# A change to a kernel

A Trainium2 kernel in raw Bass. Each change is traced through the code before it is run; then its result is given, and at the end why.

## The inputs

From the reference program:

~~~python
D_MODEL = 2048
BATCH = 1
SEQ = 256
DEPTH = 1
D_INNER_A = 3 * D_MODEL // 2
HEAD_DIM_A = 64
N_HEADS_A = D_INNER_A // HEAD_DIM_A
N_GROUPS_A = 8
HEADS_PER_GROUP = N_HEADS_A // N_GROUPS_A
D_STATE_A = 128
CONV_A = 4
CHUNK = 256
CONV_DIM_A = D_INNER_A + 2 * N_GROUPS_A * D_STATE_A
D_S5 = D_MODEL // 2
S5_GROUP = 16
N_GROUPS_S5 = D_S5 // S5_GROUP
S5_STATE = 64
D_FF = 256 * ((8 * D_MODEL // 3 + 255) // 256)
CONV_FFN = 3
EPS = 1e-6
DT_MIN = 1e-3
DT_MAX = 1e-1
EIG_MAX = -1e-4
IN_COLS = D_INNER_A + CONV_DIM_A + N_HEADS_A + D_S5 + 2 * D_MODEL
kernel_name = "hybrid_ssd_s5_gated_convffn"
~~~

The reference program's inputs, by name, type and shape:

~~~text
x: float32 [1, 256, 2048]
norm_mix_w: float32 [1, 2048]
w_in: float32 [1, 2048, 13360]
conv_a_w: float32 [1, 4, 5120]
conv_a_b: float32 [1, 5120]
dt_bias: float32 [1, 48]
a_log: float32 [1, 48]
d_a: float32 [1, 48]
norm_a_w: float32 [1, 3072]
w_proj_a: float32 [1, 3072, 2048]
s5_lam_re: float32 [1, 64, 64]
s5_lam_im: float32 [1, 64, 64]
s5_log_dt: float32 [1, 64]
s5_b_re: float32 [1, 64, 64, 16]
s5_b_im: float32 [1, 64, 64, 16]
s5_c_re: float32 [1, 64, 16, 64]
s5_c_im: float32 [1, 64, 16, 64]
s5_d: float32 [1, 1024]
w_s5_glu: float32 [1, 1024, 4096]
w_out: float32 [1, 2048, 2048]
norm_ffn_w: float32 [1, 2048]
w_up: float32 [1, 2048, 11264]
conv_ffn_w: float32 [1, 3, 11264]
conv_ffn_b: float32 [1, 11264]
w_down: float32 [1, 5632, 2048]
norm_final_w: float32 [2048]
~~~

## The kernel

This version passes the check below. Parts that the changes do not touch are left out, as marked.

~~~python
import math
from contextlib import ExitStack
import numpy as np
import concourse.bass as bass
from concourse import mybir
F32, F32R, I32 = mybir.dt.float32, mybir.dt.float32r, mybir.dt.int32
ALU, ACTF = mybir.AluOpType, mybir.ActivationFunctionType
ds = bass.ds
P = 128
L = 256
D_MODEL, D_INNER, D_S5, D_FF = 2048, 3072, 1024, 5632
HEADS, GROUPS = 48, 8
# ... lines 13 to 18 stand in the diff
RING = 4
UNIT = 4 * 256
ML = L + P
PHASES = {"u0": (1, 4, 1), "u": (3, 4, 3), "zx": (24, 4, 4), "bc": (8, 4, 4), "gate": (16, 4, 2),
          "proj": (8, 6, 2), "glu": (16, 2, 2), "out": (8, 4, 2), "up": (44, 4, 2), "down": (8, 11, 4)}
UNIT0, GROUP0, N_UNITS, N_ALL = {}, {}, 0, 0
for _n, (_g, _q, _b) in PHASES.items():
    UNIT0[_n], GROUP0[_n] = N_UNITS, N_ALL
    N_UNITS, N_ALL = N_UNITS + _g * _q, N_ALL + _g
PARM = {}
_at = 0
for _n, _w in (("norm_mix", 16), ("norm_ffn", 16), ("norm_final", 16), ("norm_a", 24), ("d_a", 24),
               ("conv_a_w", 160), ("conv_a_b", 40), ("conv_f_w", 264), ("conv_f_b", 88), ("s5_d", 8)):
    PARM[_n] = _at
# ... lines 33 to 37 left out
class Tally:
    def __init__(self, eng, sem):
        self.eng, self.sem, self.n, self.i, self.per, self.start = eng, sem, 0, None, 0, 0
    def enter(self, i, per, first=0):
        self.i, self.per, self.first, self.start = i, per, first, self.n
# ... lines 43 to 45 left out
    def begun(self, ins):
        ins.then_inc(self.sem, 1)
        self.n += 1
    def hold(self, but=0):
        n = self.n - but
        self.eng.wait_ge(self.sem, n if self.i is None else self.i * self.per + (n - self.first * self.per))
    def done(self, ins):
        self.begun(ins)
        self.hold()
def build_program(nc, a, out):
    ctx = ExitStack()
    with ctx:
        base = nc.sbuf_base + -nc.sbuf_base % 64
        room = nc.sbuf_usable_end - base
        K = 1024
        def at(name, shape, dt, off):
            size = 4 * math.prod(shape[1:])
            assert off + size <= room, (name, off, size, room)
            return nc.alloc_sbuf_tensor_at(name, shape, dt, offset=base + off)
# ... lines 65 to 83 left out
        st = [[at(f"st{r}{k}", [P, 2, L], F32, int(off * K)) for k, off in enumerate(pair)]
              for r, pair in enumerate(((136, 199), (180.5, 182.5), (184.5, 186.5), (188.5, 190.5)))]
# ... lines 86 to 92 left out
        s5in = at("s5in", [P, 3, S5T], F32, 125 * K)
        craw = at("craw", [P, 2, S5T, 16], F32, 112 * K)
        ctmp = at("ctmp", [P, 2, S5T, 16], F32, 116 * K)
        s5p = at("s5p", [P, 21, S5T], F32, 120 * K)
        s5i = at("s5i", [P, S5T], I32, 123 * K)
        iotai = at("iotai", [P, L], I32, 124 * K)
        xsq = at("xsq", [P, 4, 4, L], F32, 48 * K)
        wdt = at("wdt", [P, KT, 64], F32, 64 * K)
        W = 176 * K
        dec = [at(f"dec{k}", [P, HALF, ML], F32, W + k * 4608) for k in range(2)]
        xst = at("xst", [P, TPG, L], F32, W + 9216)
        xtok = at("xtok", [P, 2, HPG * 64], F32, W + 12288)
        cbm = at("cbm", [P, ML], F32, W + 15360)
        mask = at("mask", [P, ML], F32, W + 16896)
# ... lines 107 to 114 stand in the diff
        C = W + 21 * K
        hw = at("hw", [P, 2, L], F32, 189 * K)
        hsum = at("hsum", [P, 2, L], F32, C)
        tsum = at("tsum", [P, 2, L], F32, C + 2048)
        bst = at("bst", [P, L], F32, C + 2048)
        cpad = at("cpad", [P, 2, L + 4], F32, C + 4096)
        parm = at("parm", [P, N_PARM], F32, C + 6208)
        rs = at("rs", [P, L], F32, C + 8832)
        sq = at("sq", [P, 2, L], F32, 185 * K)
        sqacc = at("sqacc", [P, 2, L], F32, 187 * K)
        ones = at("ones", [P, P], F32, C + 9856)
        s5k = at("s5k", [P, 2, S5T], F32, C + 10368)
        dtp = at("dtp", [P, 3], F32, C + 10624)
        scr = nc.dram_tensor("decay_rows", (HEADS, L), F32).ap()
        psum = ctx.enter_context(nc.psum_tensor("psum", [P, 8, 512], F32))
        BU = [psum[:, 6:8, 0:L], psum[:, 4:6, L:2 * L]]
        YS5 = psum[:, 5, 0:L]
        CB, XP = psum[:, 4, 0:ML], [psum[:, 5, 0:ML], psum[:, 6, 0:ML]]
        YY = [psum[:, 7, 0:L], psum[:, 7, L:2 * L], psum[:, 4, 0:L]]
        NS, WARM = psum[:, 7, 0:L], psum[:, 6, 0:P]
        DTS = psum[:, 4, 0:L]
        DTT = psum[:, 5, ML:ML + 2 * HEADS].rearrange("p (s h) -> p s h", s=2)
        def sem(name):
            return ctx.enter_context(nc.semaphore(name))
        x_in, w_in, b_in = [[sem(f"{n}{k}") for k in range(4)] for n in ("x_in", "w_in", "b_in")]
        parm_in, s5_in, h_in, out_done, scr_w = map(sem, ("parm_in", "s5_in", "h_in", "out_done", "scr_w"))
        dec_in = [sem("dec_in0"), sem("dec_in1")]
        hi_ready, lo_ready, unit_used, hsum_ready, sum_ready = map(
            sem, ("hi_ready", "lo_ready", "unit_used", "hsum_ready", "sum_ready"))
        dve_step, act_step, pool_step, const_ready = map(sem, ("dve_step", "act_step", "pool_step", "const_ready"))
        c_in, parm_rest, b0_in = sem("c_in"), sem("parm_rest"), sem("b0_in")
        xsq_sum, xwhi_ready, xwlo_ready, hw_ready, hwhi_ready, hwlo_ready = map(
            sem, ("xsq_sum", "xwhi_ready", "xwlo_ready", "hw_ready", "hwhi_ready", "hwlo_ready"))
        xsq_ready, sq_ready, sqacc_ready, ns_ready, rs_ready, v_ready, vhi_ready, vlo_ready = map(
# ... lines 149 to 155 stand in the diff
            sem, ("ubs_ready", "ncz_ready", "bu_used", "modulus_ready", "ubx_in", "ubx0_in"))
        th_ready, sincos, bu_ready, ang_ready, tab_ready, x5_ready, y5_ready, cz_ready, y5_out, y5_gelu, y5_hi, y5_lo = map(
            sem, ("th_ready", "sincos", "bu_ready", "ang_ready", "tab_ready", "x5_ready", "y5_ready", "cz_ready",
                  "y5_out", "y5_gelu", "y5_hi", "y5_lo"))
        tap_ready = sem("tap_ready")
        z_done, conv_done, xbc_done, staged, cb_ready, xp_ready, scan_ready, exp_ready, m_ready, y_ready = map(
            sem, ("z_done", "conv_done", "xbc_done", "staged", "cb_ready", "xp_ready", "scan_ready", "exp_ready",
                  "m_ready", "y_ready"))
        ns_free, late_sum, late_h = map(sem, ("ns_free", "late_sum", "late_h"))
        ysum_ready, yz_ready, ysq_ready, yns_ready, yrs_ready, yv_ready, yhi_ready, ylo_ready = map(
            sem, ("ysum_ready", "yz_ready", "ysq_ready", "yns_ready", "yrs_ready", "yv_ready", "yhi_ready", "ylo_ready"))
        ga_sig, gb_sig, glu_sig, m_sum, m_hi, m_lo, conv2_done, silu2_done, f_sum, f_hi, f_lo = map(
            sem, ("ga_sig", "gb_sig", "glu_sig", "m_sum", "m_hi", "m_lo", "conv2_done", "silu2_done", "f_sum",
                  "f_hi", "f_lo"))
        block = ctx.enter_context(nc.Block())
        def col(name, n):
            return parm[:, ds(n + PARM[name], 1)]
        def sums(g, half):
            b = 2 * (g % 2)
            return psum[:, b:b + 2, half * L:half * L + L]
        @block.sync
        def _(sp):
            for c in range(4):
                sp.dma_start(xin[:, 4 * c:4 * c + 4, :], a["x"][:, 4 * c:4 * c + 4, :]).then_inc(x_in[c], 16)
                if c == 0:
                    sp.dma_start(parm[:, 0:KT], a["parm"][:, 0:KT]).then_inc(parm_in, 16)
                sp.dma_start(raw[:, c, :], a["w_u"][c]).then_inc(w_in[c], 16)
                if c == 1:
                    sp.dma_start(s5in[:, :, :], a["s5_lam"]).then_inc(s5_in, 16)
# ... lines 185 to 191 stand in the diff
                    sp.dma_start(parm[:, KT:], a["parm"][:, KT:]).then_inc(parm_rest, 16)
                    sp.dma_start(craw[:, :, :, :], a["s5_c"]).then_inc(c_in, 16)
                    sp.wait_ge(u_ready, 1)
                    sp.wait_ge(vlo_ready, 1)
                    for to, frm in ((0, 64), (64, 0)):
                        sp.dma_start(ubx0[to:to + 64, :], ub[frm:frm + 64, 0, :]).then_inc(ubx0_in, 16)
                with sp.Fori(0, groups // per) as i:
                    for j in range(per * quads):
                        n = UNIT0[name] + j
                        sp.wait_ge(lo_ready, i * (per * quads) + (n - RING + 1))
                        first = 4 if name == "u" else 0
                        sp.dma_start(raw[:, n % RING, :],
                                     a["w_" + name][ds(i * (per * quads) + (first + j), 1), :, :]
# ... lines 205 to 211 stand in the diff
                                sp.dma_start(bz[row:row + 16, k, 64 * g:64 * g + 64],
                                             a["s5_b"][2 * r + g, :, k, :]).then_inc(b0_in, 16)
            for c in range(8):
                sp.wait_ge(v_ready, 4 + c + 1)
                sp.dma_start(out[:, 2 * c:2 * c + 2, :], vn[:, 2 * c:2 * c + 2, :]).then_inc(out_done, 16)
            sp.wait_ge(out_done, 128)
        @block.gpsimd
        def _(pool):
# ... lines 220 to 225 stand in the diff
                    for g in range(2):
                        row = 32 * at_r + 16 * g
                        pool.dma_start(bz[row:row + 16, k, 64 * g:64 * g + 64],
                                       a["s5_b"][ds(blk * 8 + (2 * r + g), 1), :, k, :]
                                       .rearrange("o c n -> (o c) n")).then_inc(b_in[r], 16)
            def swap_u(blk):
                for to, frm in ((0, 64), (64, 0)):
                    pool.dma_start(ubx[to:to + 64, :], ub[frm:frm + 64, ds(blk, 1), :]
                                   .rearrange("p o n -> p (o n)")).then_inc(ubx_in, 16)
            def load_decay(g, half):
                rows = scr[ds(g * HPG + half * HALF, HALF), :]
                for lo, off in ((0, 0), (P, L)):
                    pool.dma_start(dec[half][:, :, off:off + L - lo],
                                   rows[:, lo:L].rearrange("(o h) n -> o h n", o=1).to_broadcast([P, HALF, L - lo])
                                   ).then_inc(dec_in[half], 16)
            nc.gpsimd.memset(cz[:, :, :, :], 0.0).then_inc(const_ready, 1)
            nc.gpsimd.memset(ncz[:, :, :], 0.0).then_inc(const_ready, 1)
            nc.gpsimd.memset(cpad[:, :, :], 0.0).then_inc(const_ready, 1)
            nc.gpsimd.iota(iotai[:, :], pattern=[[1, L]], base=0, channel_multiplier=0).then_inc(const_ready, 1)
            step.done(nc.gpsimd.memset(ident[:, :], 0.0))
            nc.gpsimd.affine_select(out=ident[:, :], in_=ident[:, :], compare_op=ALU.not_equal, fill=1.0, base=0,
                                    pattern=[[-1, P]], channel_multiplier=1).then_inc(const_ready, 1)
            for m, keep in ((mask, ALU.is_gt), (mask_in, ALU.is_ge)):
                step.done(nc.gpsimd.memset(m[:, :], 1.0))
                for off, width in ((0, L), (L, P)):
                    nc.gpsimd.affine_select(out=m[:, off:off + width], in_=m[:, off:off + width], compare_op=keep,
                                            fill=0.0, base=0, pattern=[[1, width]],
                                            channel_multiplier=-1).then_inc(const_ready, 1)
            def both(to, x, c, y, op0, op1):
                step.done(G.tensor_scalar(s5p[:, 20, :], x, c, None, op0))
                step.done(G.tensor_tensor(to, s5p[:, 20, :], y, op1))
            def horner(to, x, coefs):
                step.done(G.tensor_scalar(to, x, coefs[0], None, ALU.mult))
                for c in coefs[1:]:
                    both(to, to, c, x, ALU.add, ALU.mult)
            def mul(to, x, y, op=ALU.mult):
                step.done(G.tensor_tensor(to, x, y, op))
# ... lines 263 to 269 stand in the diff
            mul(s[15], lam_im, lam_im)
            G.tensor_tensor(s[14], s[14], s[15], ALU.add).then_inc(s5_square, 1)
            step.done(G.tensor_scalar(s[1], s5in[:, 2, :], -87.0, 88.0, ALU.max, ALU.min))
            step.done(G.tensor_scalar(s[2], s[1], LOG2E, MAGIC, ALU.mult, ALU.add))
            step.done(G.tensor_scalar(s[2], s[2], MAGIC, None, ALU.subtract))
            both(s[1], s[2], -LN2_HI, s[1], ALU.mult, ALU.add)
            both(s[1], s[2], -LN2_LO, s[1], ALU.mult, ALU.add)
            horner(s[3], s[1], [1.0 / math.factorial(k) for k in range(7, 0, -1)])
            step.done(G.tensor_scalar(s5i[:, :], s[2], 127.0, 8388608.0, ALU.add, ALU.mult))
            both(s[4], s[3], 1.0, s5i[:, :].bitcast(F32), ALU.add, ALU.mult)
            mul(s[6], lam_im, s[4])
            step.done(G.tensor_scalar(s[6], s[6], 1.0 / (2 * math.pi), None, ALU.mult))
            step.done(G.tensor_scalar(s[7], s[6], MAGIC, None, ALU.add))
            step.done(G.tensor_scalar(s[7], s[7], MAGIC, None, ALU.subtract))
            mul(s[6], s[6], s[7], ALU.subtract)
            G.tensor_scalar(angle, s[6], 0.5, -0.5, ALU.min, ALU.max).then_inc(th_ready, 1)
            mul(s[5], s[0], s[4])
            step.done(G.tensor_scalar(s[5], s[5], -88.0, 1.0 / 256, ALU.max, ALU.mult))
            horner(s[8], s[5], [1.0 / math.factorial(k) for k in range(6, 0, -1)])
            for _ in range(8):
                both(s[8], s[8], 2.0, s[8], ALU.add, ALU.mult)
            G.tensor_scalar(modulus, s[8], 1.0, None, ALU.add).then_inc(modulus_ready, 1)
# ... lines 292 to 294 left out
            mul(s[12], modulus, s[11])
            mul(s[12], s[8], s[12], ALU.subtract)
            mul(s[13], modulus, s[9])
            pool.wait_ge(s5_inv, 1)
            mul(s[16], s[12], s[0])
            mul(s[17], s[13], lam_im)
            mul(s[16], s[16], s[17], ALU.add)
            mul(s[16], s[16], s[15])
            mul(s[18], s[13], s[0])
            mul(s[19], s[12], lam_im)
            mul(s[18], s[18], s[19], ALU.subtract)
            mul(s[18], s[18], s[15])
# ... lines 307 to 309 left out
            pool.wait_ge(c_in, 16)
            mul(t0, cr, wide(16))
            mul(t1, ci, wide(18))
            mul(cfold[:, 0], t0, t1, ALU.subtract)
            mul(t0, cr, wide(18))
            mul(t1, ci, wide(16))
            step.done(G.tensor_scalar(t0, t0, -1.0, None, ALU.mult))
            G.tensor_tensor(cfold[:, 1], t0, t1, ALU.subtract).then_inc(s5p_ready, 1)
            def fill_c(blk):
                for g in range(2):
                    rows, at_g = slice(64 * g, 64 * g + 64), slice(16 * g, 16 * g + 16)
                    G.tensor_copy(cz[rows, :, :, at_g], cfold[rows, :, ds(blk * 4, 4), :]
                                  .rearrange("p c r n -> p r c n")).then_inc(cz_ready, 1)
                    pool.wait_ge(cz_ready, blk * 2 + (g + 1))
# ... lines 324 to 330 stand in the diff
                pool.wait_ge(bu_ready, i * 2 + 2)
                G.tensor_copy(ubs[:, :], ub[:, ds(i + 1, 1), :].rearrange("p o n -> p (o n)")).then_inc(ubs_ready, 1)
# ... lines 333 to 347 stand in the diff
                step.done(G.tensor_scalar(series, series, 1.0 / k, None, ALU.add))
# ... lines 349 to 363 stand in the diff
            with pool.Fori(0, GROUPS - 1) as i:
                for half in range(2):
                    pool.wait_ge(y_ready, i * 2 + (half + 1))
                    load_decay(i + 1, half)
            pool.wait_ge(unit_used, UNIT0["out"])
            pool.dma_start(h[:, :, :], a["x"]).then_inc(h_in, 16)
            for n in range(2):
                pool.wait_ge(ns_ready, n + 1)
                pool.wait_ge(sum_ready, GROUP0["out" if n == 0 else "down"])
                nc.gpsimd.memset(sqacc[:, :, :], 0.0).then_inc(sqacc_ready, 1)
                with pool.Fori(0, 8 - n) as i:
                    pool.wait_ge(sqacc_ready, i + (9 * n + 1))
                    pool.wait_ge(sq_ready, i + (8 * n + 1))
                    nc.gpsimd.tensor_tensor(sqacc[:, :, :], sqacc[:, :, :], sq[:, :, :],
                                            ALU.add).then_inc(sqacc_ready, 1)
        @block.scalar
        def _(act):
            step = Tally(act, act_step)
            fn = nc.scalar.activation
            def split_hi(n, ahead=0):
# ... lines 384 to 387 left out
                fn(whi[:, s, :], raw[:, s, :], ACTF.Copy).then_inc(hi_ready, 1)
            def take_hsum(g, end, gi=0, ui=0):
# ... lines 390 to 392 left out
                fn(hsum[:, :, :], sums(g, 1), ACTF.Copy).then_inc(hsum_ready, 1)
            def root(count, to, nth):
                fn(rs[:, :], NS, ACTF.Ln, bias=EPS, scale=1.0 / count).then_inc(ns_free, 1)
                act.wait_ge(ns_free, nth)
                fn(rs[:, :], rs[:, :], ACTF.Exp, scale=-0.5).then_inc(to, 1)
# ... lines 398 to 408 left out
            act.wait_ge(const_ready, 1)
            fn(rs[:, 0:1], ones[:, 0:1], ACTF.Copy)
            act.wait_ge(parm_in, 16)
            for c in range(4):
                weighed_hi(c)
                split_hi(c)
            for c in range(3):
                squares(c)
                split_hi(4 + c)
            squares(3)
            split_hi(7)
            take_hsum(0, 4)
            def group_hsum(name, i, r):
                _, per, quads, u0, g0 = phase(name)
                take_hsum(g0 + r, u0 + (r + 1) * quads, i * per, i * (per * quads))
# ... lines 424 to 441 stand in the diff
                        fn(s5p[:, 10, :], s5k[:, 0, :], ACTF.Sin, scale=TWO_PI / 2).then_inc(sincos, 1)
                    if r >= 2 and j == 0:
                        group_hsum("u", 0, r - 2)
                    if j == 1:
                        normed_hi(r - 1)
                    if r == 3 and j == 2:
                        normed_hi(3)
            act.wait_ge(parm_rest, 16)
            def angles(tile):
                f = s5k[:, 0, ds(tile, 1)]
                step.begun(fn(ang[:, 0, :], iota[:, :], ACTF.Identity, scale=f))
                step.done(fn(ang[:, 1, :], iota[:, :], ACTF.Identity, scale=f, bias=0.25))
                fn(angm[:, :, :], ang[:, :, :], ACTF.Identity, bias=MAGIC).then_inc(angm_ready, 1)
            def sines(k, count):
# ... lines 456 to 488 left out
            def minus_c(blk, start):
# ... lines 490 to 493 left out
                for g in range(2):
                    rows = slice(64 * g, 64 * g + 64)
                    fn(ncz[rows, :, 16 * g:16 * g + 16], cfold[rows, 0, ds(blk * 4, 4), :], ACTF.Copy,
# ... lines 497 to 520 left out
            act.wait_ge(u_ready, 1)
            fn(ubs[:, :], ub[:, 0, :], ACTF.Copy).then_inc(ubs_ready, 1)
            act.wait_ge(iota_ready, 1)
# ... lines 524 to 535 left out
            def group_hi(g):
                act.wait_ge(yv_ready, g + 1)
                fn(y_hl[:, ds(g * TPG, TPG), 0:L], zx[:, ds(g * TPG, TPG), 1, :], ACTF.Copy).then_inc(yhi_ready, 1)
            def gate_turn(i, prev):
# ... lines 540 to 542 left out
                def decay(half):
                    act.wait_ge(scan_ready, i * 2 + (half + 1))
                    fn(dec[half][:, :, :], dec[half][:, :, :], ACTF.Exp).then_inc(exp_ready, 1)
                def stage():
                    fn(bst[:, :], bc[:, ds(i, 1), 0, :].rearrange("p o n -> p (o n)"), ACTF.Copy).then_inc(staged, 1)
                    fn(xst[:, :, :], zx[:, ds(i * TPG, TPG), 1, :], ACTF.Copy).then_inc(staged, 1)
# ... lines 549 to 586 left out
            def proj_turn(i):
                _, per, quads, u0, g0 = phase("proj")
                start = isinstance(i, int)
                for r in range(per):
# ... lines 591 to 604 left out
                    if start and r == 1:
                        act.wait_ge(y5_gelu, 1)
                        act.wait_ge(ylo_ready, 8)
                        fn(yb_hl[:, :, 0:L], ub[:, :, :], ACTF.Copy).then_inc(y5_hi, 1)
# ... lines 609 to 611 left out
            def glu_sigmoid(g):
                act.wait_ge(sum_ready, g + (GROUP0["glu"] + 1))
                fn(tsum[:, 1, :], tsum[:, 1, :], ACTF.Sigmoid).then_inc(glu_sig, 1)
            def merged_hi(g):
                act.wait_ge(m_sum, g + 1)
                fn(act16[:, ds(g, 1), 0:L], gates[:, ds(g, 1), :], ACTF.Copy).then_inc(m_hi, 1)
# ... lines 618 to 635 left out
            def weighed_h_hi(g):
                act.wait_ge(hw_ready, g + 1)
                act.nop(nofuse=True)
                fn(nw[:, ds(g * 2, 2), 0:L], hw[:, :, :], ACTF.Copy).then_inc(hwhi_ready, 1)
            def residual_phase(name, n, i, r, prev=None, last=False):
# ... lines 641 to 647 left out
                if last and r == per - 1:
                    act.wait_ge(sqacc_ready, 17)
                    for t in range(2):
                        act.wait_ge(late_h, t + 1)
                        fn(sq[:, t, :], h[:, KT - 2 + t, :], ACTF.Square).then_inc(sq_ready, 1)
                        if t == 0:
                            fn(tsum[:, 0, 0:1], ones[:, 0:1], ACTF.Ln)
# ... lines 655 to 665 left out
            def ff_silu(g):
                act.wait_ge(conv2_done, g + 1)
                fn(tsum[:, 0, :], tsum[:, 0, :], ACTF.Silu).then_inc(silu2_done, 1)
            def ff_hi(g, skip=0):
                act.wait_ge(f_sum, g + 1)
                fn(ff[:, ds(g + skip, 1), 0:L], tsum[:, 0:1, :], ACTF.Copy).then_inc(f_hi, 1)
# ... lines 672 to 701 left out
        def _(dve):
# ... lines 703 to 708 left out
            def add_halves(to, g, gi=0):
                dve.wait_ge(hsum_ready, gi + (g + 1))
                V.tensor_tensor(to, sums(g, 0), hsum[:, :, :], ALU.add).then_inc(sum_ready, 1)
            def wide_rs(n):
                return rs[:, :].rearrange("p (o n) -> p o n", o=1).to_broadcast([P, n, L])
            def horner(to, x, coefs):
                step.done(V.tensor_scalar(to, x, coefs[0], None, ALU.mult))
                for c in coefs[1:]:
                    step.done(V.scalar_tensor_tensor(to, to, c, x, ALU.add, ALU.mult))
            def mul(to, x, y, op=ALU.mult):
                step.done(V.tensor_tensor(to, x, y, op))
            def weighed_lo(c):
                dve.wait_ge(xwhi_ready, c + 1)
                for k in range(4 * c, 4 * c + 4):
                    ins = V.scalar_tensor_tensor(nw[:, k, L:2 * L], xin[:, k, :], col("norm_mix", k), nw[:, k, 0:L],
                                                 ALU.mult, ALU.subtract)
                ins.then_inc(xwlo_ready, 1)
            dve.wait_ge(parm_in, 16)
            for c in range(4):
                weighed_lo(c)
                split_lo(c)
            split_lo(4)
            dve.wait_ge(wdt_in, 64)
            V.tensor_tensor(wdt[:, :, :], wdt[:, :, :], parm[:, 0:KT].rearrange("p (k o) -> p k o", o=1)
                            .to_broadcast([P, KT, 64]), ALU.mult).then_inc(wdt_ready, 1)
            split_lo(5)
            dve.wait_ge(xsq_ready, 3)
            mul(xsq[:, 1], xsq[:, 1], xsq[:, 2], ALU.add)
            split_lo(6)
            dve.wait_ge(xsq_ready, 4)
            V.tensor_tensor(xsq[:, 1], xsq[:, 1], xsq[:, 3], ALU.add).then_inc(xsq_sum, 1)
# ... lines 740 to 755 stand in the diff
                                                 ALU.mult, ALU.mult)
                ins.then_inc(v_ready, 1)
            def normed_lo(c):
                dve.wait_ge(vhi_ready, c + 1)
                k = slice(4 * c, 4 * c + 4)
                V.tensor_tensor(act16[:, k, L:2 * L], xin[:, k, :], act16[:, k, 0:L], ALU.subtract).then_inc(vlo_ready, 1)
            def u_group(r):
                return GROUP0["u"] + r - 1 if r else GROUP0["u0"]
            def u_sums(r):
                add_halves(ub[:, 2 * r:2 * r + 2, :], u_group(r))
            def u_scaled(r):
                dve.wait_ge(sum_ready, u_group(r) + 1)
                to = ub[:, 2 * r:2 * r + 2, :]
                V.tensor_tensor(to, to, wide_rs(2), ALU.mult).then_inc(u_ready, 1)
# ... lines 770 to 777 stand in the diff
            lo(5)
            normed(0)
            lo(6)
            normed_lo(0)
            lo(7)
            normed(1)
            lo(8)
            dt_inverse()
            dve.wait_ge(s5_square, 1)
            V.reciprocal(s5p[:, 15, :], s5p[:, 14, :]).then_inc(s5_inv, 1)
            u_sums(1)
            lo(9)
            normed_lo(1)
            u_scaled(1)
            lo(10)
            normed(2)
            lo(11)
            lo(12)
            u_sums(2)
            normed(3)
            lo(13)
            normed_lo(2)
            u_scaled(2)
            lo(14)
            normed_lo(3)
            lo(15)
# ... lines 804 to 818 left out
            def s5_inputs():
                step.hold()
                V.tensor_tensor(sx[:, 0, :], rot1[:, 0, :], rot2[:, 1, :], ALU.add).then_inc(bu_used, 1)
                step.begun(V.tensor_tensor(sx[:, 1, :], rot1[:, 1, :], rot2[:, 0, :], ALU.subtract))
            def s5_scan(tile):
                step.hold()
                m = s5k[:, 1, ds(tile, 1)].to_broadcast([P, L])
                for k in range(2):
                    step.begun(V.tensor_tensor_scan(sx[:, k, :], m, sx[:, k, :], 0.0, ALU.mult, ALU.add))
# ... lines 828 to 831 left out
            def conv_pair(to, tile, taps, w, b, ready, tap_done=False):
                for k in range(taps - (2 if tap_done else 1), -1, -1):
                    off = 3 - (taps - 1) + k
                    for t in range(2):
                        src, q = cpad[:, t, off:off + L], tile + t
                        if k == taps - 1:
                            ins = V.tensor_scalar(to[t], src, col(w, q * taps + k), col(b, q), ALU.mult, ALU.add)
                        else:
                            if not (tap_done and k == taps - 2):
                                step.hold(but=1)
                            ins = V.scalar_tensor_tensor(to[t], src, col(w, q * taps + k), to[t], ALU.mult, ALU.add)
# ... lines 843 to 845 left out
            def s5_out(blk):
                dve.wait_ge(y5_ready, blk + 1)
                to = ub[:, ds(blk, 1), :].rearrange("p o n -> p (o n)")
                V.scalar_tensor_tensor(to, to, col("s5_d", blk), YS5, ALU.mult, ALU.add).then_inc(y5_out, 1)
# ... lines 850 to 878 left out
            def mixer_turn(name, i, blk, prev):
                _, per, quads, u0, g0 = phase(name)
                start = prev[0] == "u"
                for r in range(per):
                    def lo(j):
# ... lines 884 to 887 left out
                    lo(0)
# ... lines 889 to 891 left out
                    lo(1)
                    group_conv(*before)
                    s5_scan(tile)
                    lo(2)
# ... lines 896 to 901 left out
                    lo(3)
# ... lines 903 to 912 left out
            def group_norm(g):
                dve.wait_ge(yrs_ready, g + 1)
                for k in range(TPG):
                    x = zx[:, ds(g * TPG + k, 1), 1, :].rearrange("p o n -> p (o n)")
                    ins = V.scalar_tensor_tensor(x, x, col("norm_a", g * TPG + k), rs[:, :], ALU.mult, ALU.mult)
# ... lines 918 to 923 left out
            def gate_turn(i, prev):
                _, per, quads, u0, g0 = phase("gate")
                def lo(j):
                    split_lo(u0 + j + RING, i * 8)
                def scan(half):
                    dve.wait_ge(dec_in[half], i * 32 + 32)
                    for k in range(HALF):
                        ins = V.tensor_tensor_scan(dec[half][:, k, :], dec[half][:, k, :], mask[:, :], 0.0,
                                                   ALU.add, ALU.mult)
                    ins.then_inc(scan_ready, 1)
                def blocks(half):
                    dve.wait_ge(exp_ready, i * 2 + (half + 1))
                    V.tensor_tensor(dec[half][:, :, :], dec[half][:, :, :],
                                    cbm[:, :].rearrange("p (o n) -> p o n", o=1).to_broadcast([P, HALF, ML]),
                                    ALU.mult).then_inc(m_ready, 1)
                def tokens():
# ... lines 940 to 942 left out
                    if prev is None:
                        step.done(V.tensor_copy(dtt[:, :, :], DTT))
                    for k in range(2):
                        ins = V.tensor_tensor(
# ... lines 947 to 950 left out
                    step.done(ins)
                if prev is None:
                    lo(0)
# ... lines 954 to 957 left out
                    lo(1)
                    lo(2)
                    scan(1)
                    lo(3)
# ... lines 962 to 965 left out
                else:
                    scan(0)
                    lo(0)
# ... lines 969 to 972 left out
                    lo(1)
                    lo(2)
                    group_norm(prev)
                    add_halves(gates[:, ds(i * 4, 2), :], g0, i * 2)
                    lo(3)
                    group_lo(prev)
                lo(4)
                lo(5)
# ... lines 981 to 984 left out
                for k in range(TPG):
                    x = zx[:, ds(i * TPG + k, 1), 1, :].rearrange("p o n -> p (o n)")
                    ins = V.scalar_tensor_tensor(x, x, col("d_a", i * TPG + k), YY[k], ALU.mult, ALU.add)
                step.done(ins)
                q = ds(i * TPG, TPG)
                V.tensor_tensor(zx[:, q, 1, :], zx[:, q, 1, :], zx[:, q, 0, :], ALU.mult).then_inc(yz_ready, 1)
                lo(6)
                dve.wait_ge(ysq_ready, i + 1)
                t = [zx[:, ds(i * TPG + k, 1), 0, :].rearrange("p o n -> p (o n)") for k in range(TPG)]
                mul(t[0], t[0], t[1], ALU.add)
                V.tensor_tensor(t[0], t[0], t[2], ALU.add).then_inc(ysum_ready, 1)
                lo(7)
# ... lines 997 to 1002 left out
            def proj_turn(i):
                _, per, quads, u0, g0 = phase("proj")
                start = isinstance(i, int)
                for r in range(per):
# ... lines 1007 to 1012 left out
                    add_halves(tsum[:, :, :], g0 + r, i * per)
# ... lines 1014 to 1016 left out
                    mul(to, tsum[:, :, :], to)
# ... lines 1018 to 1024 left out
            def merge(g):
                gb, ga = gates[:, ds(g + 16, 1), :], gates[:, ds(g, 1), :]
                dve.wait_ge(glu_sig, g + 1)
                mul(tsum[:, 0, :], tsum[:, 0, :], tsum[:, 1, :])
                mul(tsum[:, 0:1, :], tsum[:, 0:1, :], gb)
                V.tensor_tensor(ga, ga, tsum[:, 0:1, :], ALU.add).then_inc(m_sum, 1)
# ... lines 1031 to 1034 left out
            def glu_turn(i, r, prev):
# ... lines 1036 to 1042 left out
                add_halves(tsum[:, :, :], g0 + r, i * 2)
# ... lines 1044 to 1068 left out
            def late_adds(t):
                g, k = GROUP0["down"] + 7, KT - 2 + t
                dve.wait_ge(late_sum, t + 1)
                mul(h[:, k, :], sums(g, 0)[:, t, :], h[:, k, :], ALU.add)
                V.tensor_tensor(h[:, k, :], sums(g, 1)[:, t, :], h[:, k, :], ALU.add).then_inc(late_h, 1)
                dve.wait_ge(late_h, t + 1)
                step.begun(V.tensor_scalar(vn[:, k, :], h[:, k, :], col("norm_final", k), None, ALU.mult))
            def residual_phase(name, i, r, prev=None, last=False):
# ... lines 1077 to 1095 left out
                mul(hg, hg, hsum[:, :, :], ALU.add)
                V.tensor_tensor(hg, sums(g0 + r, 0), hg, ALU.add).then_inc(sum_ready, 1)
# ... lines 1098 to 1106 left out
            def ff_product(g):
                dve.wait_ge(silu2_done, g + 1)
                V.tensor_tensor(tsum[:, 0, :], tsum[:, 0, :], tsum[:, 1, :], ALU.mult).then_inc(f_sum, 1)
            def ff_lo(g, skip=0):
                dve.wait_ge(f_hi, g + 1)
                to = ff[:, ds(g + skip, 1), :]
                V.tensor_tensor(to[:, :, L:2 * L], tsum[:, 0:1, :], to[:, :, 0:L], ALU.subtract).then_inc(f_lo, 1)
                dve.wait_ge(f_lo, g + 1)
            def up_turn(i, r, prev, skip=0):
# ... lines 1116 to 1125 left out
                mul(cpad[:, :, 3:3 + L], cpad[:, :, 3:3 + L], wide_rs(2))
                conv_pair([tsum[:, t, :] for t in range(2)], i * 4 + 2 * r, 3, "conv_f_w", "conv_f_b", conv2_done)
# ... lines 1128 to 1148 left out
            for c in range(8):
                k = slice(2 * c, 2 * c + 2)
                V.tensor_tensor(vn[:, k, :], vn[:, k, :], wide_rs(2), ALU.mult).then_inc(v_ready, 1)
        @block.tensor
        def _(pe):
            mm = nc.tensor.matmul
            def unit(name, r, q, act, i=0):
# ... lines 1156 to 1161 left out
                for k in range(4):
# ... lines 1163 to 1166 left out
                    def cols(t):
                        return slice(k * L + t * P, k * L + t * P + P)
                    for t in tiles:
                        mm(psum[:, b + t, :], whi[:, s, cols(t)], x, start=first, stop=False)
                    for t in tiles:
                        ins = mm(psum[:, b + t, L:2 * L], wlo[:, s, cols(t)], x[:, 0:L], start=False, stop=last)
                ins.then_inc(unit_used, 1)
            def ones_sum(parts):
                for k, x in enumerate(parts):
                    ins = mm(NS, ones[:, :], x, start=k == 0, stop=k == len(parts) - 1)
                return ins
            pe.wait_ge(const_ready, 1)
            for k in range(24):
                mm(WARM, ones[:, :], ones[:, :], start=True, stop=True)
            for q in range(4):
                pe.wait_ge(xwlo_ready, q + 1)
                unit("u0", 0, q, nw)
            pe.wait_ge(wdt_ready, 1)
            for k in range(KT):
                ins = mm(DTS[64 * (k % 2):64 * (k % 2) + 64], wdt[:, k, :], xin[:, k, :], start=k < 2, stop=k >= KT - 2)
            ins.then_inc(dts_ready, 1)
            pe.wait_ge(xsq_ready, 1)
            for k in range(4):
                mm(NS, ones[:, :], xsq[:, 0, k, :], start=k == 0, stop=False)
            pe.wait_ge(xsq_sum, 1)
            for k in range(4):
                ins = mm(NS, ones[:, :], xsq[:, 1, k, :], start=False, stop=k == 3)
            ins.then_inc(ns_ready, 1)
# ... lines 1195 to 1201 stand in the diff
                if not (first and r == 0):
                    pe.wait_ge(bu_used, blk * 4 + r)
                if first:
                    pe.wait_ge(b0_in, 256)
                for j in () if first else (r, r + 1):
                    pe.wait_ge(b_in[j], blk * 64)
                if first:
                    pe.wait_ge(ubx0_in, 32)
                else:
                    pe.wait_ge(ubx_in, blk * 32)
                for k, u in enumerate((ubs, ubx0 if first else ubx)):
                    for j in (r, r + 1):
                        rows = slice(32 * (j ^ 2 * k), 32 * (j ^ 2 * k) + 32)
                        ins = mm(BU[j % 2][:, k, :], bz[rows, k, :], u[rows, :], start=True, stop=True)
# ... lines 1216 to 1243 left out
            def gate_turn(i, prev):
                def heads(half):
                    pe.wait_ge(m_ready, i * 2 + (half + 1))
                    for k in range(HALF):
                        hd = half * HALF + k
                        y = YY[hd // 2][64 * (hd % 2):64 * (hd % 2) + 64]
                        x = slice(64 * hd, 64 * hd + 64)
                        mm(y, xtok[:, 0, x], dec[half][:, k, 0:L], start=True, stop=False)
                        ins = mm(y[:, P:L], xtok[:, 1, x], dec[half][:, k, L:ML], start=False, stop=True)
                    ins.then_inc(y_ready, 1)
                unit("gate", 0, 0, act16, i)
                if prev is not None:
                    unit("gate", 0, 1, act16, i)
                    group_squares(prev)
                else:
                    unit("gate", 0, 1, act16, i)
                    unit("gate", 0, 2, act16, i)
                    s5_products(7)
                    unit("gate", 0, 3, act16, i)
                    pe.wait_ge(y5_out, 8)
                pe.wait_ge(staged, i * 2 + 2)
                c = bc[:, ds(i, 1), 1, :].rearrange("p o n -> p (o n)")
                mm(CB[:, 0:L], bst[:, 0:P], c, start=True, stop=True)
                mm(CB[:, L:ML], bst[:, P:L], c[:, P:L], start=True, stop=True).then_inc(cb_ready, 1)
# ... lines 1268 to 1274 stand in the diff
                ins.then_inc(xp_ready, 1)
                if prev is not None:
                    unit("gate", 0, 2, act16, i)
                    unit("gate", 0, 3, act16, i)
                unit("gate", 1, 0, act16, i)
                if prev is None:
                    for q in range(1, 4):
                        unit("gate", 1, q, act16, i)
                else:
                    pe.wait_ge(ns_free, i + 1)
                heads(0)
                heads(1)
                if prev is not None:
                    for q in range(1, 4):
# ... lines 1289 to 1292 left out
            def late_tile(t):
                _, quads, per = PHASES["down"]
                b = 2 * ((GROUP0["down"] + 2 * per - 1) % 2) + t
                for q in (quads - 2, quads - 1):
# ... lines 1297 to 1300 left out
                    for k in range(4):
                        x, w = ff[:, 4 * q + k + KT, :], slice(k * L + t * P, k * L + t * P + P)
                        mm(psum[:, b, :], whi[:, s, w], x, start=False, stop=False)
                        ins = mm(psum[:, b, L:2 * L], wlo[:, s, w], x[:, 0:L], start=False,
# ... lines 1305 to 1334 left out
            for k in range(4):
                if k >= 2:
                    pe.wait_ge(sq_ready, 14 + k)
                ins = mm(NS, ones[:, :], (sqacc if k < 2 else sq)[:, k % 2, :], start=k == 0, stop=k == 3)
            ins.then_inc(ns_ready, 1)
    return nc
def _units(w):
    rows, cols = w.shape
    w = w.reshape(rows // 512, 4, P, cols // 256, 256).transpose(3, 0, 2, 1, 4)
# ... lines 1344 to 1352 left out
def kernel(**inputs):
# ... lines 1354 to 1357 left out
    cut = np.cumsum([0, D_INNER, D_INNER, 1024, 1024, HEADS, D_S5, 2 * D_MODEL])
# ... lines 1359 to 1366 left out
    a = {
# ... lines 1368 to 1372 left out
        "dtp": np.ascontiguousarray(np.stack([v["dt_bias"][0], v["a_log"][0]], axis=1)),
# ... lines 1374 to 1392 left out
~~~

## The check

Each version is built for the chip and then run in the instruction-level simulator with its race detector on. The run must end, and the outputs must be finite and agree with the reference within bounds. A version can fail by a data race, a semaphore race, a deadlock, NaN or inf, wrong values, a read of memory that it has not written, or a refusal by the build. The simulator fills memory that was never written with NaN and refuses most reads of bytes that still belong to an earlier tile.

## Change 1, to the kernel above

~~~diff
--- before.py
+++ after.py
@@ -13,6 +13,7 @@
 HPG = HEADS // GROUPS
 HALF = HPG // 2
 TPG = D_INNER // GROUPS // P
+DT = 64 + HEADS
 EPS, EIG_MAX = 1e-6, -1e-4
 KT = D_MODEL // P
 S5T = 32
@@ -107,8 +108,8 @@
         mask_in = at("mask_in", [P, ML], F32, W + 18432)
         ident = at("ident", [P, P], F32, W + 19968)
         dtt = at("dtt", [P, 2, HEADS], F32, W + 20480)
-        dtx, dte, dtd = (at(n, [P, L], F32, k * K) for n, k in (("dtx", 126), ("dte", 127), ("dtd", 124)))
-        dtw = at("dtw", [P, 3, L], F32, 152 * K)
+        dtx, dte, dtd = (at(n, [P, P], F32, 126 * K + k * 512) for k, n in enumerate(("dtx", "dte", "dtd")))
+        dtw = at("dtw", [P, 3, P], F32, 152 * K)
         ncz = at("ncz", [P, 4, 32], F32, W + 20864)
         ubx0 = at("ubx0", [P, L], F32, 155 * K)
         ubx = at("ubx", [P, L], F32, W)
@@ -149,7 +150,8 @@
             sem, ("xsq_ready", "sq_ready", "sqacc_ready", "ns_ready", "rs_ready", "v_ready", "vhi_ready", "vlo_ready"))
         dtp_in, dt_in, dt_exp, dt_row, dt_inv = map(
             sem, ("dtp_in", "dt_in", "dt_exp", "dt_row", "dt_inv"))
-        wdt_in, wdt_ready, dts_ready, dt_half = map(sem, ("wdt_in", "wdt_ready", "dts_ready", "dt_half"))
+        wdt_in, wdt_ready, dts_ready, dt_half, dt_sum, dt_scaled = map(
+            sem, ("wdt_in", "wdt_ready", "dts_ready", "dt_half", "dt_sum", "dt_scaled"))
         s5_square, s5_inv, s5p_ready, u_ready, iota_ready, angm_ready = map(
             sem, ("s5_square", "s5_inv", "s5p_ready", "u_ready", "iota_ready", "angm_ready"))
         ubs_ready, ncz_ready, bu_used, modulus_ready, ubx_in, ubx0_in = map(
@@ -185,7 +187,9 @@
             for c in range(4):
                 sp.dma_start(wdt[:, 4 * c:4 * c + 4, :],
                              a["w_dt"][c].rearrange("p (k n) -> p k n", k=4)[:, :, 0:64]).then_inc(wdt_in, 16)
-            sp.dma_start(dtp[0:HEADS, 0:2], a["dtp"]).then_inc(dtp_in, 16)
+            sp.wait_ge(const_ready, 2)
+            for lo in (0, 64):
+                sp.dma_start(dtp[lo:lo + HEADS, 0:2], a["dtp"]).then_inc(dtp_in, 16)
             for name in list(PHASES)[1:]:
                 groups, quads, per = PHASES[name]
                 if name == "zx":
@@ -205,7 +209,7 @@
                                      .rearrange("o p n -> (o p) n")).then_inc(w_in[n % RING], 16)
                         if name == "u" and 2 <= j < 10:
                             if j == 2:
-                                sp.wait_ge(const_ready, 2)
+                                sp.wait_ge(const_ready, 3)
                             r, g = (j - 2) // 2, j % 2
                             for k, at_r in ((0, r), (1, r ^ 2)):
                                 row = 32 * at_r + 16 * g
@@ -220,6 +224,7 @@
             step = Tally(pool, pool_step)
             G = nc.gpsimd
             nc.gpsimd.memset(ones[:, :], 1.0).then_inc(const_ready, 1)
+            nc.gpsimd.memset(dtp[:, :], 0.0).then_inc(const_ready, 1)
             nc.gpsimd.memset(bz[:, :, :], 0.0).then_inc(const_ready, 1)
             def load_b(blk, r):
                 for k, at_r in ((0, r), (1, r ^ 2)):
@@ -263,7 +268,7 @@
             s = [s5p[:, k, :] for k in range(20)]
             lam_im, angle, modulus = s5in[:, 1, :], s5k[:, 0, :], s5k[:, 1, :]
             pool.wait_ge(s5_in, 16)
-            pool.wait_ge(const_ready, 11)
+            pool.wait_ge(const_ready, 12)
             G.tensor_copy(iota[:, :], iotai[:, :]).then_inc(iota_ready, 1)
             step.done(G.tensor_scalar(s[0], s5in[:, 0, :], EIG_MAX, None, ALU.min))
             mul(s[14], s[0], s[0])
@@ -324,7 +329,7 @@
             pool.wait_ge(s5p_ready, 1)
             fill_c(0)
             pool.wait_ge(u_ready, 4)
-            def next_block(i):
+            def load_next(i):
                 pool.wait_ge(bu_ready, i * 2 + 1)
                 load_b(i + 1, 0)
                 load_b(i + 1, 1)
@@ -333,15 +338,15 @@
                 swap_u(i + 1)
                 load_b(i + 1, 2)
                 load_b(i + 1, 3)
+            def fill_next(i):
                 pool.wait_ge(y5_ready, i + 1)
                 fill_c(i + 1)
-            next_block(0)
-            dt = rs[0:HEADS, :]
-            ratio, square, series = (dtw[0:HEADS, k, :] for k in range(3))
+            load_next(0)
+            dt = rs[0:DT, 0:P]
+            ratio, square, series = (dtw[0:DT, k, :] for k in range(3))
             pool.wait_ge(dt_inv, 1)
             pool.wait_ge(vlo_ready, 1)
-            pool.wait_ge(u_ready, 4)
-            mul(ratio, dtd[0:HEADS, :], dte[0:HEADS, :])
+            mul(ratio, dtd[0:DT, :], dte[0:DT, :])
             mul(square, ratio, ratio)
             step.done(G.tensor_scalar(series, square, 1.0 / 13, None, ALU.mult))
             for k in (11, 9, 7, 5, 3):
@@ -349,15 +354,18 @@
                 mul(series, series, square)
             step.done(G.tensor_scalar(series, series, 1.0, 2.0, ALU.add, ALU.mult))
             mul(series, series, ratio)
-            step.done(G.tensor_scalar(square, dtx[0:HEADS, :], 0.0, None, ALU.max))
+            step.done(G.tensor_scalar(square, dtx[0:DT, :], 0.0, None, ALU.max))
             mul(dt, series, square, ALU.add)
-            G.tensor_scalar(ratio, dt, dtp[0:HEADS, 2:3], -1.0, ALU.mult, ALU.mult).then_inc(dt_row, 1)
+            G.tensor_scalar(ratio, dt, dtp[0:DT, 2:3], -1.0, ALU.mult, ALU.mult).then_inc(dt_row, 1)
             pool.wait_ge(dt_row, 1)
-            pool.dma_start(scr[:, :], ratio).then_inc(scr_w, 16)
-            pool.wait_ge(scr_w, 16)
+            for k in range(2):
+                pool.dma_start(scr[:, k * P:k * P + P], dtw[64 * k:64 * k + HEADS, 0, :]).then_inc(scr_w, 16)
+            fill_next(0)
             with pool.Fori(1, 7) as i:
-                next_block(i)
+                load_next(i)
+                fill_next(i)
             pool.wait_ge(bu_ready, 16)
+            pool.wait_ge(scr_w, 32)
             load_decay(0, 0)
             pool.wait_ge(y5_ready, 8)
             load_decay(0, 1)
@@ -424,18 +432,21 @@
             def normed_hi(c):
                 act.wait_ge(v_ready, c + 1)
                 fn(act16[:, 4 * c:4 * c + 4, 0:L], xin[:, 4 * c:4 * c + 4, :], ACTF.Copy).then_inc(vhi_ready, 1)
+            fn(tsum[:, 0, 0:1], ones[:, 0:1], ACTF.Ln)
             act.wait_ge(dts_ready, 1)
-            fn(tsum[0:64, 1, :], DTS[64:128], ACTF.Copy).then_inc(dt_half, 1)
+            for k in range(2):
+                fn(tsum[64 * k:64 * k + 64, 1, 0:P], DTS[64 - 64 * k:128 - 64 * k, k * P:k * P + P], ACTF.Copy
+                   ).then_inc(dt_half, 1)
             act.wait_ge(ns_ready, 1)
             root(D_MODEL, rs_ready, 1)
             for r in range(1, 4):
                 for j in range(4):
                     split_hi(UNIT0["u"] + r * 4 + j)
                     if r == 1 and j == 0:
-                        act.wait_ge(dtp_in, 16)
-                        fn(dtp[0:HEADS, 2:3], dtp[0:HEADS, 1:2], ACTF.Exp).then_inc(dt_exp, 1)
+                        act.wait_ge(dtp_in, 32)
+                        fn(dtp[0:DT, 2:3], dtp[0:DT, 1:2], ACTF.Exp).then_inc(dt_exp, 1)
                         act.wait_ge(dt_in, 1)
-                        fn(dte[0:HEADS, :], dte[0:HEADS, :], ACTF.Exp).then_inc(dt_exp, 1)
+                        fn(dte[0:DT, :], dte[0:DT, :], ACTF.Exp).then_inc(dt_exp, 1)
                     if r == 2 and j == 3:
                         act.wait_ge(th_ready, 1)
                         fn(s5p[:, 9, :], s5k[:, 0, :], ACTF.Sin, scale=TWO_PI).then_inc(sincos, 1)
@@ -740,16 +751,19 @@
             split_lo(7)
             def dt_inputs():
                 dve.wait_ge(rs_ready, 1)
-                mul(tsum[0:64, 0, :], tsum[0:64, 0, :], rs[0:64, :])
-                dve.wait_ge(dtp_in, 16)
-                x = dtx[0:HEADS, :]
-                step.done(V.tensor_scalar(x, tsum[0:HEADS, 0, :], dtp[0:HEADS, 0:1], None, ALU.add))
-                V.scalar_tensor_tensor(dte[0:HEADS, :], x, -1.0, x, ALU.mult, ALU.min).then_inc(dt_in, 1)
+                for k in range(2):
+                    rows = slice(64 * k, 64 * k + 64)
+                    V.tensor_tensor(tsum[rows, 0, 0:P], tsum[rows, 0, 0:P], rs[rows, k * P:k * P + P], ALU.mult
+                                    ).then_inc(dt_scaled, 1)
+                dve.wait_ge(dt_scaled, 2)
+                dve.wait_ge(dtp_in, 32)
+                x = dtx[0:DT, :]
+                step.done(V.tensor_scalar(x, tsum[0:DT, 0, 0:P], dtp[0:DT, 0:1], None, ALU.add))
+                V.scalar_tensor_tensor(dte[0:DT, :], x, -1.0, x, ALU.mult, ALU.min).then_inc(dt_in, 1)
             def dt_inverse():
                 dve.wait_ge(dt_exp, 2)
-                dve.wait_ge(iota_ready, 1)
-                step.done(V.tensor_scalar(dtd[0:HEADS, :], dte[0:HEADS, :], 2.0, None, ALU.add))
-                V.reciprocal(dtd[0:HEADS, :], dtd[0:HEADS, :]).then_inc(dt_inv, 1)
+                step.done(V.tensor_scalar(dtd[0:DT, :], dte[0:DT, :], 2.0, None, ALU.add))
+                V.reciprocal(dtd[0:DT, :], dtd[0:DT, :]).then_inc(dt_inv, 1)
             def normed(c):
                 for k in range(4 * c, 4 * c + 4):
                     ins = V.scalar_tensor_tensor(xin[:, k, :], xin[:, k, :], col("norm_mix", k), rs[:, :],
@@ -770,8 +784,12 @@
             def lo(j):
                 split_lo(UNIT0["u"] + j)
             u_sums(0)
-            dve.wait_ge(dt_half, 1)
-            mul(tsum[0:64, 0, :], DTS[0:64], tsum[0:64, 1, :], ALU.add)
+            dve.wait_ge(dt_half, 2)
+            for k in range(2):
+                rows = slice(64 * k, 64 * k + 64)
+                V.tensor_tensor(tsum[rows, 0, 0:P], DTS[rows, k * P:k * P + P], tsum[rows, 1, 0:P], ALU.add
+                                ).then_inc(dt_sum, 1)
+            dve.wait_ge(dt_sum, 2)
             dt_inputs()
             lo(4)
             u_scaled(0)
@@ -1195,7 +1213,7 @@
             for r in range(3):
                 for q in range(4):
                     unit("u", r, q, nw)
-            pe.wait_ge(const_ready, 11)
+            pe.wait_ge(const_ready, 12)
             pe.wait_ge(u_ready, 1)
             def s5_drive(blk, r, first=False):
                 pe.wait_ge(ubs_ready, blk + 1)
@@ -1268,7 +1286,8 @@
                 if prev is None:
                     pe.wait_ge(dt_row, 1)
                     for k in range(2):
-                        nc.tensor.transpose(DTT[:, k, :], rs[0:HEADS, k * P:k * P + P], ident[0:HEADS, 0:HEADS])
+                        rows = slice(64 * k, 64 * k + HEADS)
+                        nc.tensor.transpose(DTT[:, k, :], rs[rows, 0:P], ident[rows, rows])
                 for k in range(2):
                     for t in range(TPG):
                         ins = nc.tensor.transpose(XP[k][:, t * P:t * P + P], xst[:, t, k * P:k * P + P], ident[:, :])
~~~

### Trace

1. Hunks in order.
- `DT = 112`.
- `dtx/dte/dtd` become [P,128] at 126K, 126K+512 and 126K+1024; `dtw` becomes [P,3,128] at 152K.
- New semaphores `dt_sum`, `dt_scaled`.
- SP waits `const_ready` 2, then loads `dtp` twice (rows 0:48 and 64:112).
- The wait before the `bz` loads goes 2→3; Pool gains a `dtp` memset; the full-count waits go 11→12.
- `next_block` splits into `load_next` and `fill_next`; the dt chain runs on 112 rows between them; a duplicate `u_ready` wait goes.
- `scr` is written by two DMAs, with the wait moved to 32 before `load_decay(0, 0)`.
- ACT gains an early Ln into `tsum[:, 0, 0:1]` and two crossed half copies from `DTS` (bank 4).
- DVE sum and scale run in two halves; `dt_inverse` loses `iota_ready`.
- PE transposes `rs[0:48]` and `rs[64:112]` into `DTT` (bank 5).

2. Does `const_ready` still name the right writes? Pool order is ones 1, dtp 2, bz 3, cz 4, ncz 5, cpad 6, iota 7, ident 8, mask 9 and 10, mask_in 11 and 12. The total is 12, matching both edited waits. SP's 2 covers `dtp` and its 3 covers `bz`. ACT's and PE's wait of 1 needs only `ones`. Pool reaches these memsets without waiting, so SP's new wait cannot block for ever.

3. Space. dtx is 126K..126.5K, dte ..127K, dtd ..127.5K. The old dtx and dte covered 126K..128K, so nothing new is touched. `s5in` ends at 125K+384. The old `dtd` sat on `iotai` at 124K, which explains the removed `iota_ready` wait. Does DVE lose another ordering with it? `dt_inverse()` is followed at once by `dve.wait_ge(s5_square, 1)`, which Pool raises after its wait of 12 and the iota copy. Nothing printed depends on the gap.

4. DTS halves. PE puts even k in partitions 0:64 and odd k in 64:128 of bank 4. ACT k=0 copies `DTS[64:128, 0:128]` to `tsum[0:64,1]`; k=1 copies `DTS[0:64, 128:256]` to `tsum[64:128,1]`. DVE waits `dt_half` 2, then adds `DTS[0:64, 0:128]` for k=0 and `DTS[64:128, 128:256]` for k=1. Rows 0:64 thus hold tokens 0..127 and rows 64:128 tokens 128..255, each a full sum. ACT and DVE do not meet on bank 4 because of the wait for 2. The two SBUF inputs of the scaling op, `tsum[rows]` and `rs[rows]`, start in the same quadrant.

5. The ACT Ln writes `tsum[:,0,0:1]` before the copies that raise `dt_half`. The ACT queue is strict FIFO and DVE writes that column after `dt_half` 2. Its input `ones` was covered by `const_ready` 1. The Ln of 1 is finite.

6. DVE chain. Two `dt_sum` and two `dt_scaled` increments are waited in full. `dtp_in` reaches 32 after both loads. `dtx[0:112]` reads `tsum[0:112,0,0:128]`, all written, and `dtp[0:112,0:1]`, where rows 48:64 are zero from the memset. Columns 48:64 of `wdt` are loaded (`[:, :, 0:64]`), so these rows hold whatever the host placed there; that host code is left out. They never leave: the stores take `64*k : 64*k+48` and so do the transposes. `dt_exp` still counts two and `dt_inv` one.

7. Pool dt chain. It now starts before `y5_ready` 1. It writes `rs[0:112,0:128]`: are the readers finished? `pool.wait_ge(u_ready, 4)` before `load_next(0)` covers `u_scaled(3)` and `normed(3)` earlier on DVE, so the removed second wait was redundant. Its write to `dtw` at 152K keeps `vlo_ready` 1; the allocation under it is in left-out lines. The chain waits for nothing that depends on `fill_next(0)`: `dt_inv` is early, `bu_ready` 1 and 2 need block 0 only, and `cz` block 0 was filled before. No cycle appears.

8. `scr`. For k=0, `scr[:,0:128]` comes from rows 0:48; for k=1, `scr[:,128:256]` from rows 64:112. Both add to `scr_w`, and 32 means both landed. `load_decay(0, 0)` follows that wait. Whether another tensor takes 152K before it depends on left-out lines; nothing printed shows such a writer.

9. Transposes. Rows are 0:48 for k=0 and 64:112 for k=1. `ident[64:112, 64:112]` is a 48×48 identity that starts on the same partition as its data. The output is [128,48] at columns 384:432 and then 432:480 of bank 5. The values are right: `DTT[:,1,:]` holds tokens 128..255. Start partition 64 is legal.

10. Can these two PE writes overlap? The row tile follows the operands' start partition. Before, both sat at row 0. Now k=0 is at array row 0 and k=1 at row 64, with K=48 each, so both fit 64-row tiles of one tiling mode. Both write all four quadrants of bank 5. The loop is
`nc.tensor.transpose(DTT[:, k, :], rs[rows, 0:P], ident[rows, rows])`
with no increment or wait between trips. The Trainium skill's PSUM page says different row tiles cannot access one bank at the same time and that software must synchronise them. It reports PSUM_COLLISION for two TensorE writes from different row tiles into one bank × quadrant, with disjoint columns no help for colliding accesses generally. The TensorE page has matmuls in distinct row groups starting about 4 ns apart, so program order does not separate them.

11. Does other printed code show such an unguarded pair? In `s5_drive`, r=0: (k0,j0) row 0 to bank 6, (k0,j1) row 32 to bank 4, (k1,j0) row 64 to bank 7, (k1,j1) row 96 to bank 5. Each row tile has its own bank, and the next r waits for `bu_used`. The heads in `gate_turn` use full K and differ by column tile. So the new pair is the only printed one where two row tiles share a bank with no wait.

12. Weighing. Counts, halves, aliases and the Pool reordering close on printed lines. The remaining fault is the pair of row-tiled transposes into bank 5, unordered on every run. Values would probably agree, so the forecast is a PSUM bank conflict reported by the race detector. The doubt is whether the detector models row tiles within TensorE; if it does not, the version should pass.

Verdict before the run: it fails with a data race (chance of passing: 42 in 100).

### Result

The version failed with a data race.

~~~text
PsumBankConflict: PSUM bank conflict (core 0): PE WRITE(psum) and the earlier PE WRITE(psum) both use PSUM bank 5, partitions 0-31, and nothing orders them: the earlier instruction is PE instruction #2611 and engine PE is only synchronized with PE instructions through #2592. PSUM collision: two Tensor Engine matmuls from different row tiles (stationary operands at SBUF partitions 0 and 64, tiling mode 64x128) write the same PSUM bank quadrant (partitions 0-127 and 0-127) without ordering. The PE array runs different row tiles of one tiling mode concurrently; on trn2 this is NRT error 1004 (PSUM_COLLISION) at 4 or more fp32 columns per matmul and silently wrong sums at 1-2 columns.
Prior Instruction I-8037 :  PE Matmult wait:S[dt_row]>=1 out=[dt.float32@psum_set+2944:[[4096, 128], [1, 48]]] in=[dt.float32@ident_99_set:[[128, 48], [1, 48]], dt.float32@rs_114_set:[[256, 48], [1, 128]]] start_tensor_calc=True stop_tensor_calc=True is_transpose=True tile_size=(64, 128) tile_position=(0, 0) 
Current Instruction I-8038 :  PE Matmult out=[dt.float32@psum_set+2992:[[4096, 128], [1, 48]]] in=[dt.float32@ident_99_set+8256:[[128, 48], [1, 48]], dt.float32@rs_114_set+16384:[[256, 48], [1, 128]]] start_tensor_calc=True stop_tensor_calc=True is_transpose=True tile_size=(64, 128) tile_position=(64, 0) 
~~~

## Trying a fix

Step 10 found it: I-8037 and I-8038 are its two `DTT` transposes, row tiles at partitions 0 and 64, both writing bank 5 with nothing between. One transpose over `rs[0:DT]` removes the second row tile, so no pair is left to order.

~~~diff
--- before.py
+++ after.py
@@ -135,5 +135,5 @@
         NS, WARM = psum[:, 7, 0:L], psum[:, 6, 0:P]
         DTS = psum[:, 4, 0:L]
-        DTT = psum[:, 5, ML:ML + 2 * HEADS].rearrange("p (s h) -> p s h", s=2)
+        DTT = psum[:, 5, ML:ML + P].rearrange("p (s h) -> p s h", s=2)[:, :, 0:HEADS]
         def sem(name):
             return ctx.enter_context(nc.semaphore(name))
@@ -1286,7 +1286,5 @@
                 if prev is None:
                     pe.wait_ge(dt_row, 1)
-                    for k in range(2):
-                        rows = slice(64 * k, 64 * k + HEADS)
-                        nc.tensor.transpose(DTT[:, k, :], rs[rows, 0:P], ident[rows, rows])
+                    nc.tensor.transpose(psum[:, 5, ML:ML + DT], rs[0:DT, 0:P], ident[0:DT, 0:DT])
                 for k in range(2):
                     for t in range(TPG):
~~~

One 112-row transpose fills columns 384 to 495 of bank 5. `DTT` reads 384 to 431 and 448 to 495, all written, and `XP` ends at 384. Rows 48 to 63 of `rs` are written by Pool and must only be finite, which rests on the left-out host code. The remaining doubt is a later fault in the moved `dtw` lifetime that this stop hid. Chance of passing: 85 in 100.

The patched version passed the check.

The run confirms the cause and the forecast; the patched version was not run on a chip. The patch cures the fault: one row tile writes both halves, so no ordering is needed. The two-half packing stays; the price is 16 unused columns, 432 to 447. That rows 48 to 63 stay finite rested on left-out host code, and this run showed no fault there.

## Why change 1 failed

The deciding rule is in the Trainium skill's PSUM page and in the message: different row tiles of one tiling mode may run at the same time, so two such writes to one bank and quadrant need ordering. In the passing kernel both transposes read `rs[0:HEADS, ...]`, the same row tile, which protected them. A chip is exposed too: at 48 fp32 columns the page and the message give error 1004. That was not run.

The trace in hindsight. The forecast was right; steps 9 and 10 decided it. The result settles step 12's doubt: the checker does model row tiles inside TensorE. Step 12's "Values would probably agree" was a guess that no run shows. Step 7 rested on left-out lines for what lies under `dtw`, as did step 8; step 6 left the padding columns of `wdt` to unseen host code. The patched version, which keeps those parts, passed, so the check found no fault there. So step 12's claim that aliases "close on printed lines" was false for `dtw`. Step 3's "nothing new is touched" holds for the byte offsets only: `dtx` and `dte` were used on rows 0 to 47 before, and rows 48 to 111 at those offsets are newly written.

To carry over. When a change moves a small TensorE operand to another start partition, work out each instruction's row tile and output bank. Two writes from different row tiles of one tiling mode that would meet in one bank and quadrant need separate banks or quadrants, the same row tile for both, or a wait or an explicit drain that orders them, even with disjoint columns and adjacent program order; merging them into one instruction over a single row tile also removes the pair.
